# A change to a kernel

A Trainium2 kernel in raw Bass. Each change is traced through the code before it is run; then its result is given, and at the end why.

## The inputs

From the reference program:

~~~python
D_MODEL = 1024
BATCH = 1
SEQ = 1024
DEPTH = 2
DEC_BATCH = 8
DEC_SEQ = 8
PAST_LEN = 4096
PAGE_SIZE = 128
HEAD_DIM = 64
NSA_HEADS = 12
NSA_KV_HEADS = 2
NSA_GROUP = NSA_HEADS // NSA_KV_HEADS
NSA_WIDTH = NSA_HEADS * HEAD_DIM
NSA_KV_WIDTH = NSA_KV_HEADS * HEAD_DIM
CMP_BLOCK = 64
CMP_HIDDEN = 128
SLC_BLOCK = CMP_BLOCK
SLC_TOPN = 16
WINDOW = 512
Q_CHUNK = 64
FORCED_SCORE = 1e4
XATTN_HEADS = 4
XATTN_WIDTH = XATTN_HEADS * HEAD_DIM
N_MEM = 256
POOL_WINDOWS = (2, 4, 8, 16)
POOL_GROUPS = len(POOL_WINDOWS)
POOL_GROUP_DIM = 192
POOL_WIDTH = POOL_GROUPS * POOL_GROUP_DIM
POOL_STATE = max(POOL_WINDOWS) - 1
MIX_WIDTH = NSA_WIDTH + XATTN_WIDTH
NSA_IN_WIDTH = NSA_WIDTH + 6 * NSA_KV_WIDTH + 3 * NSA_HEADS + XATTN_WIDTH
POOL_IN_WIDTH = POOL_WIDTH + XATTN_WIDTH
D_FF = 2816
CONV_WIDTH = 3
REL_BUCKETS = 32
REL_MAX_DIST = 128
N_NSA_LAYERS = (DEPTH + 1) // 2
N_POOL_LAYERS = DEPTH // 2
EPS = 1e-6
NEG_INF = -1e30
kernel_name = 'nsa_pool_hybrid_decode_step'
~~~

The reference program's inputs, by name, type and shape:

~~~text
x_prompt: float32 [1, 1024, 1024]
x_sample: float32 [8, 8, 1024]
cache_nsa_kv: float32 [1, 320, 128, 4, 2, 64]
cache_nsa_win: float32 [1, 8, 512, 2, 2, 64]
cache_mem_kv: float32 [2, 8, 256, 2, 4, 64]
state_pool: float32 [1, 8, 15, 768]
state_ffn_conv: float32 [2, 8, 2, 5632]
page_table: int32 [8, 32]
mem_prompt: float32 [1, 256, 1024]
rel_bias: float32 [32, 12]
g_mix: float32 [2, 1024]
g_mem: float32 [2, 1024]
g_ffn: float32 [2, 1024]
w_in_nsa: float32 [1, 1024, 1828]
q_gain_nsa: float32 [1, 64]
k_gain_nsa: float32 [1, 64]
cmp_pos: float32 [1, 2, 64, 64]
cmp_w1: float32 [1, 2, 64, 64, 128]
cmp_b1: float32 [1, 2, 128]
cmp_w2: float32 [1, 2, 128, 64]
cmp_b2: float32 [1, 2, 64]
w_in_pool: float32 [1, 1024, 1024]
w_pool_grp: float32 [1, 4, 192, 192]
pool_scale: float32 [1, 768]
w_mem_kv: float32 [2, 1024, 512]
xq_gain: float32 [2, 64]
xk_gain: float32 [2, 64]
w_out: float32 [2, 1024, 1024]
w_up: float32 [2, 1024, 5632]
conv_w: float32 [2, 3, 5632]
conv_b: float32 [2, 5632]
w_down: float32 [2, 2816, 1024]
~~~

## The kernel

This version passes the check below. Parts that the changes do not touch are left out, as marked.

~~~python
from contextlib import ExitStack
import math
import numpy as np
import concourse.bass as bass
from concourse import mybir
F32 = mybir.dt.float32
F32R = mybir.dt.float32r
I32 = mybir.dt.int32
ALU = mybir.AluOpType
ACT = mybir.ActivationFunctionType
X = mybir.AxisListType.X
P = 128
D_MODEL = 1024
KC = D_MODEL // P
SEQ = 1024
# ... lines 16 to 24 left out
G, R = 2, 6
# ... lines 26 to 34 left out
XH = 4
NMEM = 256
DFF = 2816
FC = DFF // P
# ... lines 39 to 54 left out
KH = KC // 2
BLOCKS = 7
RING = 4
QUARTERS = 6
PAIRS = (3, 3, 3, 2)
SPACE = 3 * 2 * KC * P + 2 * KH * P + KH * P
ROWS_UP = KH * BLOCKS
EXT = 2 + TE + B * (2 + L)
Y_AT = -(-2 * EXT // 8) * 8
CHUNK = -(-TH // P)
UP_PLACE = (0, 1, 6, 3, 4, 2, 5)
DOWN_SLOTS = (8, 4, 5, 3, 2, 6, 7, 0, 1)
SUM_ORDER = (3, 4, 2, 6)
DOWN_ORDER = tuple(range(BLOCKS))
GATED_ORDER = (3, 2, 4, 6), (3, 4, 6, 2)
JOINT_PARTS = (0,)
Z_Q, Z_KS, Z_KW, Z_XQ, Z_KC, Z_VC, Z_VS, Z_VW, Z_GATE = 0, 6, 7, 8, 10, 11, 12, 13, 14
NZ = 15
NORMED = 10
WHOLE = NORMED + 2
def pairs(eng, n, body, between=None):
    if between:
        body(0, 0, 0)
        body(1, 0, 1)
        between()
    if n // 2:
        with eng.Fori(1 if between else 0, n // 2) as j:
            body(j * 2, j, 0)
            body(j * 2 + 1, j, 1)
    if n % 2:
        body(n - 1, n // 2, 0)
def rest_of_pairs(eng, n, body, done):
    if done == 0:
        pairs(eng, n, body)
    else:
        if done == 1:
            body(1, 0, 1)
        with eng.Fori(1, n // 2) as j:
            body(j * 2, j, 0)
            body(j * 2 + 1, j, 1)
        if n % 2:
            body(n - 1, n // 2, 0)
class Kernel:
    def __init__(self, nc, ctx, ins, outs):
        self.nc, self.ctx, self.ins, self.outs = nc, ctx, ins, outs
        self.made, self.at = 0, {}
        self.sems_of, self.sems = None, []
        self.cleared = []
    def sb(self, ctx, name, shape, dtype=F32):
        self.made += 1
# ... lines 105 to 110 stand in the diff
        for s in sems:
            self.nc.gpsimd.sem_clear(s)
        self.cleared = sems
    def sem(self, ctx, name):
        if self.sems_of is not ctx:
            self.sems_of, self.sems = ctx, []
            ctx.callback(self.retire, self.sems)
        self.made += 1
        self.sems.append(self.nc.alloc_semaphore(f"{name}_{self.made}"))
        return self.sems[-1]
def wait_apart(k, eng, sem, value):
    eng.wait_ge(sem, value)
    eng.sem_inc(k.passed, 1)
LOOKUP = 32
HELD = -(-T // (2 * (CB // 2) * G * 2))
def load_pages(k, sp, b, pages, dst, loaded):
    with sp.Fori(0, PAGES // LOOKUP) as i:
        _, found = k.nc.values_load_multi_w_load_instructions(
            k.cst["page_table"][0:1, bass.ds(b * PAGES + i * LOOKUP, LOOKUP)], engines=(mybir.EngineType.SP,),
            min_val=0, max_val=k.n_pages - 1, skip_runtime_bounds_check_because="VectorE clamped the table to the pages that exist")
        for x in range(LOOKUP):
            sp.dma_start(dst[:, bass.ds(i * LOOKUP + x, 1), :].rearrange("p a n -> p (a n)"), pages[found[x]]).then_inc(loaded, 16)
def load_some_pages(k, eng, kind, b, a, e, pages, dst, loaded):
    _, found = k.nc.values_load_multi_w_load_instructions(
        k.cst["page_table"][0:1, b * PAGES + a:b * PAGES + e], engines=(kind,), min_val=0, max_val=k.n_pages - 1,
        skip_runtime_bounds_check_because="VectorE clamped the table to the pages that exist")
    for x in range(a, e):
        eng.dma_start(dst[:, x, :], pages[found[x - a]]).then_inc(loaded, 16)
def bank_set(k, s):
    return k.ps[:, 3 * s:3 * s + 3, :].rearrange("p b n -> p (b n)")[:, 0:T]
def cut_set(k, s):
    return k.ps[:, CUTS * s:CUTS * s + CUTS, 0:CUT]
def in_cuts(ap):
    return ap.rearrange("p (b n) -> p b n", b=CUTS)
def with_banks(k, s, *aps):
    split = (CUTS - 1) * CUT
    full = [ap[:, 0:split].rearrange("p (b n) -> p b n", n=CUT) for ap in aps]
    return ((*full, cut_set(k, s)[:, 0:CUTS - 1, :]),
            (*(ap[:, split:TE] for ap in aps), cut_set(k, s)[:, CUTS - 1, 0:TE - split]))
def samples(ap):
    return ap[:, SEQ:TE].rearrange("p (b q) -> p b q", b=B)
def load_constants(k, octx, names):
    for n in names:
        k.cst[n] = k.sb(octx, n, CONSTANTS[n])
    with ExitStack() as ctx:
        loaded = k.sem(ctx, "constants_loaded")
        block = ctx.enter_context(k.nc.Block())
        @block.sync
        def _(sp):
            for n in names:
                sp.dma_start(k.cst[n][:], k.ins[n]).then_inc(loaded, 16)
            sp.wait_ge(loaded, 16 * len(names))
def bias_views(k, area):
    flat = area[:, :, :, :].rearrange("p a b n -> p (a b n)")
    used = [0]
    def take(shape):
        n = math.prod(shape)
        used[0] += n
        names = "abc"[:len(shape)]
        return flat[:, used[0] - n:used[0]].rearrange(f"p ({' '.join(names)}) -> p {' '.join(names)}", **dict(zip(names, shape)))
# ... lines 171 to 178 left out
    def __init__(self, k, ctx, x, out, gain, room, loaded=None):
# ... lines 180 to 201 left out
        for done, cols, src, after in ((self.tail_rooted, slice(SEQ, T), self.tail(), self.tail_summed),
                                       (self.rooted, slice(0, SEQ), self.body(), self.summed)):
# ... lines 204 to 260 left out
class Weights:
    def __init__(self, k, ctx, name, cols, over=None):
# ... lines 263 to 265 left out
        else:
            self.whole, self.high, self.low = (
                k.nc.alloc_sbuf_tensor_at(n, [P, 2, cols], kind, offset=k.at[over.name] + 8 * cols * i) for i, (n, kind) in enumerate(kinds))
# ... lines 269 to 318 left out
def project(k, name, w, w_src, n, terms, make_tokens, read, following=(), late_load=None, next_w=None, part_following=True, norm=None):
# ... lines 320 to 417 left out
def first_stage(k, ctx, w, x, x_loaded, parts, z, gain, clamped, rows_loaded):
# ... lines 419 to 424 left out
    def cut(t, at, shape):
        n = math.prod(shape)
        flat = t[:, :, :].rearrange("p a n -> p (a n)")[:, at:at + n]
        return flat.rearrange("p (a b) -> p a b", a=shape[0])
    def over(t, at, name, shape, kind):
        return nc.alloc_sbuf_tensor_at(name, [P, *shape], kind, offset=k.at[t.name] + 4 * at)
# ... lines 431 to 477 left out
    def keys_bank(layer, ch):
        return k.ps[:, 4 * layer + ch, 0:NMEM]
# ... lines 480 to 525 left out
    def _(pe):
# ... lines 527 to 537 left out
        def products(layer, i):
# ... lines 539 to 542 left out
            for ch in range(2):
                at = slice(ch * P, (ch + 1) * P)
                for n, (a, b) in enumerate(((wh, mh), (wh, ml), (wl, mh))):
                    pe.matmul(keys_bank(layer, ch), a[:, at], b, start=i == 0 and n == 0, stop=i == KC - 1 and n == 2)
# ... lines 547 to 691 left out
def front(k, z, zs, spare, comp_k, comp_v, w1, gates, rows_loaded):
# ... lines 693 to 702 left out
    with ExitStack() as ctx:
# ... lines 704 to 803 left out
        def _(pe):
# ... lines 805 to 820 left out
            def hidden_layer(b, between=()):
# ... lines 822 to 825 left out
                todo = list(between)
# ... lines 827 to 851 left out
            def own_move(x):
# ... lines 853 to 855 left out
                for lp in range(2):
                    src = z[:, Z_KC + kv, 0:SEQ].rearrange("p (n l) -> p l n", l=2)[:, lp, :]
                    last = pe.matmul(k.ps[lp * HD:(lp + 1) * HD, 7, :], c["ident"][:, g * HD:(g + 1) * HD], src, start=True, stop=True)
                last.then_inc(own_moved, 1)
            def turn_values(i):
                if i >= 2:
                    pe.wait_ge(values_copied, i - 1)
                for t in range(4):
                    at = (4 * (i % 2) + t) * P
                    last = pe.transpose(k.ps[:, 6 + i % 2, t * P:(t + 1) * P], z[:, Z_VS + i // 2, at:at + P], c["ident"][:, :])
# ... lines 866 to 870 left out
            for t in range(QT):
                last = pe.transpose(k.ps[:, 2 + 5 * (t // 4), (t % 4) * P:(t % 4 + 1) * P], z[:, Z_GATE, t * P:(t + 1) * P], c["ident"][:, :])
# ... lines 873 to 965 left out
                    at = PAGES // 2 + (m - 1) * 4
                    load_half(1, at, at + 4)
            act.wait_ge(head_summed, NORMED)
            act.activation(in_cuts(head_rstd), head_sums, ACT.Sqrt, bias=c["head_bias"][:, 0:1], scale=c["head_scale"][:, 0:1]).then_inc(head_rooted, 1)
            act.activation(z[:, Z_GATE, :], z[:, Z_GATE, :], ACT.Sigmoid).then_inc(gates_on, 1)
            act.wait_ge(head_inverted, 1)
            act.wait_ge(parts_cleared, 1)
            act.activation(rstd_parts[0:HN, 0, :], head_rstd, ACT.Copy).then_inc(head_rounded, 1)
            act.wait_ge(bias_ready, 1)
            for b in range(B):
                cols = QP if b < B - 1 else WIDE
                act.wait_ge(hidden, b + 1)
                if b >= 2:
                    act.wait_ge(mapped, b - 1)
                for kv in range(2):
                    last = act.activation(hid[:, b % 2, kv, 0:cols].rearrange("p (g a c) -> p a g c", g=G, c=2),
                                          hidden_bank(b, kv, cols).rearrange("p (a g c) -> p a g c", g=G, c=2), ACT.Gelu_apprx_tanh, bias=bias[:, kv:kv + 1])
                last.then_inc(active, 1)
                if b + 2 < B:
                    load_half(b + 2)
            act.wait_ge(summed, 1)
            act.activation(rms[:, :], key_sums, ACT.Sqrt, bias=c["norm_bias"][:, Z_KS:Z_KS + 1],
                           scale=c["norm_scale"][:, Z_KS:Z_KS + 1]).then_inc(rooted, 1)
def prompt_attention(k, z, gates, area, comp_k, comp_v, mix):
    nc, c = k.nc, k.cst
    WK = WINDOW + P
    CUTW = 3 * P
    NEAR = 2 * P
    SMALL = 4 * P
    RING = 3
    PERIODS = [(i, x) for i in range(R) for x in range(QT // 2)]
    NP = len(PERIODS)
    AHEAD = 3
    SB, TB = 4, 2
    units = [(i, t) for i, x in PERIODS for t in (x, QT - 1 - x)]
    UN = len(units)
    with ExitStack() as ctx:
        sel_small = k.sb(ctx, "logits_selected_small", [P, RING, G, SMALL])
        win_small = k.sb(ctx, "logits_window_small", [P, RING, G, SMALL])
        sel_large = k.sb(ctx, "logits_selected_large", [P, RING - 1, G, SEQ])
        win_large = k.sb(ctx, "logits_window_large", [P, RING - 1, G, WK])
        lc = k.sb(ctx, "logits_blocks", [P, 2 * RING, G, NCP])
        mx = k.sb(ctx, "maxima", [P, 2 * RING, G * 3, 3])
        nmx = k.sb(ctx, "negated_maxima", [P, 2 * RING, G * 3])
        sums = k.sb(ctx, "sums", [P, 2 * RING, G * 3])
        coef = k.sb(ctx, "coefficients", [P, 2 * RING, G * 3])
        pt = k.sb(ctx, "probs_turned", [P, 4, 512])
        flat_z = z[:, :, :].rearrange("p a n -> p (a n)")
        def thirds(zt):
            third = zt[:, Z_KC:Z_GATE, :].rearrange("p a n -> p (a n)")
# ... lines 1016 to 1027 stand in the diff
        tails_loaded = k.sem(ctx, "bias_tails_loaded")
        scored = k.sem(ctx, "scored")
# ... lines 1030 to 1035 stand in the diff
        valued = k.sem(ctx, "valued")
        placed = k.sem(ctx, "outputs_placed")
        block = ctx.enter_context(nc.Block())
        def slot(u):
            return u // 2 % RING * 2 + u % 2
        def selected(u):
            s = u // 2 % RING
            if u % 2 == 0:
                return sel_small[:, s, :, :]
            return sel_large[:, s, :, :] if s < RING - 1 else third_sel
        def window(u):
            s = u // 2 % RING
            if u % 2 == 0:
                return win_small[:, s, :, :]
            return win_large[:, s, :, :] if s < RING - 1 else third_win
        def to_turn(u, what):
            s = u // 2 % RING
            if what == "c":
                return turn_lc[:, slot(u), :, :]
            if u % 2 == 0:
                return (turn_sel_small if what == "s" else turn_win_small)[:, s, :, :]
            if s < RING - 1:
                return (turn_sel_large if what == "s" else turn_win_large)[:, s, :, :]
            return turn_third_sel if what == "s" else turn_third_win
        def widths(u):
            w = (units[u][1] + 1) * P
            return w, w if u % 2 == 0 else WK
        def group_list(u):
            t = units[u][1]
            first = 0 if u % 2 == 0 else t - 4
            every = [("s", y * P, y) for y in range(t + 1)]
            every += [("w", (y - first) * P, y) for y in range(first, t + 1)]
            every += [("c", 0, 0)]
            return [(u, every[y:y + 2]) for y in range(0, len(every), 2)]
        groups, ends = [], []
        for u in range(UN):
            groups += group_list(u)
            ends.append(len(groups))
        NGR = len(groups)
        NB = -(-NGR // 2)
        def phase_list(x):
            wl, ws = (QT - x) * P, (x + 1) * P
            first = wl - WK
            recent = ("large", ("keys", Z_KW, first, first + CUTW), [("edge", "w", 0, 0, P, 0), ("far", "w", P, P, CUTW - P, 1)])
            nearest = ("large", ("both", wl - NEAR, wl), [("near", "s", 0, wl - NEAR, NEAR, 2), ("near", "w", NEAR, CUTW, NEAR, 2)])
            oldest = min(CUTW, wl - NEAR) if x == 3 else {0: 2, 1: 1, 2: 2}[x] * P
            old = ("large", ("blocks", oldest), [("blocks", "c", 0, 0, NCP, 0), ("far", "s", NCP, 0, oldest, 0)])
            middle = [("large", ("keys", Z_KS, oldest, wl - NEAR), [("far", "s", 0, oldest, wl - NEAR - oldest, 1)])] if oldest < wl - NEAR else []
            def causal(branch, at):
                n = min(ws, NEAR)
                return [("near", branch, at + ws - n, ws - n, n, 0)] + ([("far", branch, at, 0, ws - n, 1)] if ws > n else [])
# ... lines 1087 to 1127 left out
        def _(pe):
# ... lines 1129 to 1137 left out
                return (flat_z[d, behind_blocks:behind_blocks + 2 * T].rearrange("p (s n) -> p s n", s=2)[:, :, 0:NCP + at[0]],
                        2 * (NCP + at[0]))
            def score(p, f):
                i, x = PERIODS[p]
                at = base[p] + f
                if at >= SB // G:
                    pe.wait_ge(taken, G * (at - SB // G + 1))
                query, what, _ = lists[p][f]
                t = x if query == "small" else QT - 1 - x
                for g in range(G):
                    d = group_rows(g)
                    keys, n = moving(d, what)
                    out_at = bank(at, g)[:, 0:n]
                    if "both" in what[0]:
                        out_at = out_at.rearrange("p (s n) -> p s n", s=2)
                    last = pe.matmul(out_at, z[d, i, t * P:(t + 1) * P], keys, start=True, stop=True)
                if f == 0 and x == 3:
                    for g in range(G):
                        d = group_rows(g)
                        last = pe.matmul(bank(at, g)[:, CUTW:CUTW + NCP], z[d, i, x * P:(x + 1) * P], flat_z[d, Z_KS * T - NCP:Z_KS * T], start=True, stop=True)
                last.then_inc(scored, 1)
            def turn(a):
                if a >= NGR:
                    return
                u, group = groups[a]
                if a == 0 or groups[a - 1][0] != u:
                    pe.wait_ge(scaled, u + 1)
                if a >= TB:
                    pe.wait_ge(copied, a - TB + 1)
                for y, (what, col, _) in enumerate(group):
                    src, w = to_turn(u, what), NCP if what == "c" else P
                    for g in range(G):
                        at_col = (2 * y + g) * P
                        last = pe.transpose(turned_bank(a)[0:w, at_col:at_col + P].bitcast(F32R), src[:, g, col:col + w], ident_r[:, :])
                last.then_inc(turned, 1)
            def values(a):
                if a >= NGR:
                    return
                u, group = groups[a]
                pe.wait_ge(copied, a + 1)
                first = a == 0 or groups[a - 1][0] != u
                if first and u >= 2:
                    pe.wait_ge(placed, u - 1)
                for y, (what, _, tile) in enumerate(group):
                    for g in range(G):
                        d = group_rows(g)
                        w, v = {"s": (P, k.vals[:, 0, tile, d]), "w": (P, k.vals[:, 1, tile, d]), "c": (NCP, comp_v[0:NCP, B, d])}[what]
                        last = pe.matmul(out(u)[d, :], v, pt[0:w, a % 4, (2 * y + g) * P:(2 * y + g + 1) * P],
                                         start=first and y == 0, stop=what == "c")
                if group[-1][0] == "c":
# ... lines 1188 to 1193 stand in the diff
                        score(p, f)
                turn(2 * j + 2)
                turn(2 * j + 3)
                if j >= 0:
                    for p, f in places.get(2 * j + 1, ()):
                        score(p, f)
                    values(2 * j)
                    values(2 * j + 1)
# ... lines 1202 to 1208 stand in the diff
            def far(h, n):
                return k.near_bias[:, h, 0:1].broadcast_to([P, n])
            def take(dst, src, bias, u, which, x):
                return dve.tensor_tensor_reduce(dst, src, bias, 1.0, LOWEST, ALU.add, ALU.max, mx[:, slot(u), which, x:x + 1])
            def blocks(u, at, g, col):
                i, t = units[u]
                return take(lc[:, slot(u), g, :], bank(at, g)[:, col:col + NCP], k.block_bias[:, i + g * R, 16 - 2 * t:32 - 2 * t], u, g * 3 + 2, 0)
            def lower(u):
                s = slot(u)
                dve.drain()
                dve.tensor_reduce(nmx[:, s, :], mx[:, s, :, :], X, ALU.max)
                dve.drain()
                dve.tensor_scalar(nmx[:, s, :], nmx[:, s, :], -1.0, None, ALU.mult)
                dve.drain()
                dve.tensor_tensor(lc[:, s, :, :], lc[:, s, :, :], nmx[:, s, 2:6:3].rearrange("p (g o) -> p g o", o=1).broadcast_to([P, G, NCP]),
                                  ALU.add).then_inc(biased, 1)
            def phase(p, f):
                at = base[p] + f
                small, large = 2 * p, 2 * p + 1
                i, x = PERIODS[p]
                dve.wait_ge(scored, at + 1)
                if f == 0:
                    if p == 2:
                        dve.wait_ge(rows_stored, 16)
                    if x < 2:
                        dve.memset(mx[:, slot(small), :, 1], LOWEST)
                        dve.drain()
                    elif x == 3:
                        dve.memset(mx[:, slot(large), 0:6:3, 1], LOWEST)
                        dve.drain()
                query, _, takes = lists[p][f]
                u = small if query == "small" else large
                for g in range(G):
                    h = i + g * R
                    b = bank(at, g)
                    for bias, branch, col, dst_at, n, piece in takes:
                        if bias == "blocks":
                            last = blocks(u, at, g, col)
                        else:
                            dst = selected(u) if branch == "s" else window(u)
                            add = {"near": near(h)[:, NEAR - n:NEAR] if n <= NEAR else None, "far": far(h, n), "edge": k.edge_bias[:, h, :]}[bias]
                            last = take(dst[:, g, dst_at:dst_at + n], b[:, col:col + n], add, u, g * 3 + (branch == "w"), piece)
                    if f == 0 and x == 3:
                        last = blocks(small, at, g, CUTW)
                    last.then_inc(taken, 1)
                if f + 1 < len(lists[p]) and query == "small" and lists[p][f + 1][0] == "large":
                    lower(small)
                elif f == len(lists[p]) - 1:
                    lower(large)
            def weigh(u):
# ... lines 1259 to 1380 left out
def sample_attention(k, octx, zs, comp_k, comp_v, mix, past, spare, past_spare, first, following):
# ... lines 1382 to 1394 left out
    with ExitStack() as ctx:
# ... lines 1396 to 1400 left out
        def in_spare(rows, *shape):
            at, used[0] = used[0], used[0] + math.prod(shape)
            names = "abc"[:len(shape)]
            return spare[0:rows, at:used[0]].rearrange(f"p ({' '.join(names)}) -> p {' '.join(names)}", **dict(zip(names, shape)))
# ... lines 1405 to 1485 left out
        def _(pe):
            w.start_pe(pe)
            ident = c["ident"]
            for _ in range(20):
                pe.transpose(k.ps[:, 7, 0:P], ident[:, :], ident[:, :])
# ... lines 1491 to 1500 left out
            for b in range(B):
                for v in range(2):
                    last = pe.transpose(k.ps[0:L, 4 + b // 2, (b % 2 * 2 + v) * P:(b % 2 * 2 + v + 1) * P], zs[:, Z_VS + v, of_sample(b)], ident[:, :])
# ... lines 1504 to 1510 left out
            for b in range(B):
                last = pe.transpose(k.ps[0:NCS, 3 * (b // 4), (b % 4) * ROWS:(b % 4 + 1) * ROWS], lc[:, b, :], ident[0:ROWS, 0:ROWS])
# ... lines 1513 to 1531 left out
            def turn(b, n):
# ... lines 1533 to 1538 left out
                for x, (what, col, w, _) in enumerate(turn_groups[n]):
                    src = ls[b % 2] if what == "s" else lw[0:ROWS, b % 2, :]
                    last = pe.transpose(k.ps[0:w, 4 + at % 2, x * ROWS:(x + 1) * ROWS], src[:, col:col + w], ident[0:ROWS, 0:ROWS])
# ... lines 1542 to 1560 left out
            def turn_back(b):
# ... lines 1562 to 1564 left out
                pe.transpose(k.ps[:, 3, 0:ROWS], os_[:, :], ident[0:ROWS, 0:ROWS]).then_inc(back, 1)
# ... lines 1566 to 1639 left out
        def _(dve):
# ... lines 1641 to 1660 left out
            for ch, add in ((0, k.row_tail[:, P:P + L]), (1, k.row_window[:, WINDOW:WIN])):
                dve.tensor_tensor(newl[:, :, ch, :], scores[:, :, ch, :], add.rearrange("p (o q) -> p o q", o=1).broadcast_to([ROWS, B, L]), ALU.add)
# ... lines 1663 to 1724 left out
                dve.reciprocal(cf[:, b, :], sums[:, b, :])
                dve.drain()
                dve.tensor_tensor(cf[:, b, 0:1], cf[:, b, 0:1], co[:, b, 2:3], ALU.mult)
                dve.tensor_tensor(cf[:, b, 1:2], cf[:, b, 1:2], co[:, b, 1:2], ALU.mult)
                dve.drain()
                dve.wait_ge(valued, b + 1)
                dve.scalar_tensor_tensor(out=os_[:, :], in0=outputs(b, 1), scalar=cf[:, b, 1:2], in1=oc[:, b, :], op0=ALU.mult, op1=ALU.add)
                dve.drain()
                dve.scalar_tensor_tensor(out=os_[:, :], in0=outputs(b, 0), scalar=cf[:, b, 0:1], in1=os_[:, :], op0=ALU.mult,
                                         op1=ALU.add).then_inc(combined, 1)
            def place(b):
                dve.wait_ge(back, b + 1)
                for g in range(G):
                    rows = slice(g * HD, (g + 1) * HD)
                    last = dve.tensor_copy(mix[rows, 0:R, SEQ + b * L:SEQ + (b + 1) * L],
                                           k.ps[rows, 3, g * GR:(g + 1) * GR].rearrange("p (r q) -> p r q", r=R))
                last.then_inc(placed, 1)
            for u in range(NS):
                take(0, u)
            for b in range(B):
                def ahead(u):
                    if b + 1 < B:
                        take(b + 1, u)
                copy(dve, b, 0)
                ahead(0)
                ahead(1)
                if b:
                    combine(b - 1)
                ahead(2)
                for n in range(2, NG):
                    if n % 2 == 0:
                        copy(dve, b, n)
                    if n == 6 and b:
                        place(b - 1)
                    ahead(n + 1)
            combine(B - 1)
            place(B - 1)
    w.finish_stage(0, following)
    return w
def memory_attention(k, layer, xq, mix_out, past=None, ahead=0, reload=None):
    nc, c = k.nc, k.cst
    NB4 = 4
    STEPS = QT + B // NB4
    with ExitStack() as ctx:
        keys = k.sb(ctx, "sample_mem_keys", [P, B, 2, NMEM])
        vals = k.sb(ctx, "sample_mem_values", [P, B, 2, 2 * P])
        qd = k.sb(ctx, "mem_queries_diagonal", [P, 2, B, XH, L])
        pr = k.sb(ctx, "mem_probs", [P, 2, XH * NMEM])
        mx = k.sb(ctx, "mem_maxima", [P, 2, XH])
        sums = k.sb(ctx, "mem_sums", [P, 2, XH])
# ... lines 1775 to 1781 stand in the diff
        exped = k.sem(ctx, "mem_exped")
        turned = k.sem(ctx, "mem_turned")
        first_copied = k.sem(ctx, "mem_first_half_copied")
        second_copied = k.sem(ctx, "mem_second_half_copied")
        valued = k.sem(ctx, "mem_valued")
        normed = k.sem(ctx, "mem_normed")
        back = k.sem(ctx, "mem_turned_back")
        stored = k.sem(ctx, "mem_mixed")
        reloaded = k.sem(ctx, "tokens_reloaded")
        block = ctx.enter_context(nc.Block())
        @block.sync
        def _(sp):
            sp.dma_start(keys[:], k.ins["cmem_k"][layer].rearrange("b p n -> p b n").rearrange("p b (c n) -> p b c n", c=2)).then_inc(loaded, 16)
            sp.dma_start(vals[:], k.ins["cmem_v"][layer].rearrange("b p n -> p b n").rearrange("p b (c n) -> p b c n", c=2)).then_inc(loaded, 16)
            for b in range(ahead):
                past.load(k, sp, b)
            if reload:
                sp.dma_start(reload[0][:], reload[1]).then_inc(reloaded, 16)
                sp.wait_ge(reloaded, 16)
        def score_view(n):
            return k.ps[:, 2 * (n % 2):2 * (n % 2) + 2, :].rearrange("p b n -> p (b n)")
        def head_at(y):
            return 2 * (y % 2) + y // 2
        def turns_before(n, x):
            return 2 * n + x if n <= QT else QT + n + x
        def halves_of(n):
            return 2 if n < QT else 1
        VALUES, BACK = 6, 7
        @block.tensor
        def _(pe):
            def score(n):
                if n >= STEPS:
                    return
                if n >= 2:
                    pe.wait_ge(exped, n - 1)
                sv = score_view(n)
                if n < QT:
                    for y in range(XH):
                        h = head_at(y)
                        rows = slice((h % 2) * HD, (h % 2 + 1) * HD)
                        last = pe.matmul(sv[:, y * NMEM:(y + 1) * NMEM], xq[rows, h // 2, n * P:(n + 1) * P],
                                         k.mem_k[rows, layer, h // 2, :], start=True, stop=True)
                else:
                    if n == QT:
                        pe.wait_ge(placed, 1)
                        pe.wait_ge(loaded, 32)
                    for x in range(NB4):
                        b = (n - QT) * NB4 + x
                        for ch in range(2):
                            last = pe.matmul(sv[32 * x:32 * x + 32, 0:NMEM], qd[:, ch, b, :, :].rearrange("p h q -> p (h q)"),
                                             keys[:, b, ch, :], start=ch == 0, stop=ch == 1)
                last.then_inc(scored, 1)
            def turn(n, x):
                if n >= STEPS or x >= halves_of(n):
                    return
                if x == 0:
                    pe.wait_ge(exped, n + 1)
                    if n >= 1:
                        pe.wait_ge(first_copied, n)
# ... lines 1841 to 1847 stand in the diff
                    return
                pe.wait_ge(first_copied if x == 0 else second_copied, n + 1)
                if x == 0 and n >= 1:
                    pe.wait_ge(normed, n)
                s = 2 * (n % 2) + x
                if n < QT:
                    for hh in range(2):
                        h = head_at(2 * x + hh)
                        for mt in range(2):
                            last = pe.matmul(k.ps[:, VALUES, h * HD:(h + 1) * HD], pt[:, s, (2 * hh + mt) * P:(2 * hh + mt + 1) * P],
                                             k.mem_v[:, layer, mt, h * HD:(h + 1) * HD], start=mt == 0, stop=mt == 1)
                else:
                    for xx in range(NB4):
                        b = (n - QT) * NB4 + xx
                        for mt in range(2):
                            last = pe.matmul(k.ps[32 * xx:32 * xx + 32, VALUES, 0:2 * P], pt[:, s, mt * P + 32 * xx:mt * P + 32 * xx + 32],
                                             vals[:, b, mt, :], start=mt == 0, stop=mt == 1)
                if x + 1 == halves_of(n):
                    last.then_inc(valued, 1)
            def turn_back(n):
                pe.wait_ge(normed, n + 1)
# ... lines 1869 to 1878 stand in the diff
            for n in range(STEPS):
                turn(n + 1, 0)
                values(n, 0)
                turn(n + 1, 1)
                if n >= 1:
                    turn_back(n - 1)
                values(n, 1)
                score(n + 3)
            turn_back(STEPS - 1)
        @block.vector
        def _(dve):
            def maximum(n):
                if n >= STEPS:
                    return
                dve.wait_ge(scored, n + 1)
                heads = XH if n < QT else 1
                if n >= 2:
                    dve.wait_ge(exped, n - 1)
                dve.tensor_reduce(mx[:, n % 2, 0:heads], score_view(n)[:, 0:heads * NMEM].rearrange("p (h n) -> p h n", h=heads), X, ALU.max)
                dve.drain()
                dve.tensor_scalar(mx[:, n % 2, 0:heads], mx[:, n % 2, 0:heads], -1.0, None, ALU.mult).then_inc(maxed, 1)
            def copy_first(n):
                if n >= STEPS:
                    return
                heads, w = (XH, 512) if n < QT else (1, 2 * P)
                dve.wait_ge(exped, n + 1)
                dve.reciprocal(rs[:, n % 4, 0:heads], sums[:, n % 2, 0:heads])
                dve.wait_ge(turned, turns_before(n, 0) + 1)
                if n >= 2:
                    dve.wait_ge(valued, n - 1)
                dve.tensor_copy(pt[:, 2 * (n % 2), 0:w], k.ps[:, 4, 0:w]).then_inc(first_copied, 1)
            def norm(n):
                dve.wait_ge(valued, n + 1)
                if n >= 2:
                    dve.wait_ge(back, n - 1)
                dve.drain()
                if n < QT:
                    dve.tensor_tensor(o[:, n % 2, :].rearrange("p (a b d) -> p a b d", a=2, b=2), k.ps[:, VALUES, 0:2 * P].rearrange("p (a b d) -> p a b d", a=2, b=2),
# ... lines 1917 to 1922 stand in the diff
            dve.drain()
            for h in range(XH):
                rows = slice((h % 2) * HD, (h % 2 + 1) * HD)
                dve.tensor_copy(qd[rows, h // 2, :, h, :], samples(xq[rows, h // 2, :]))
            dve.drain().then_inc(placed, 1)
            copy_first(0)
            maximum(2)
            for n in range(STEPS):
                copy_first(n + 1)
                norm(n)
                maximum(n + 3)
        @block.scalar
        def _(act):
            def place(n):
                act.wait_ge(back, n + 1)
                if n < QT:
                    last = act.activation(mix_out[:, :, n * P:(n + 1) * P], k.ps[:, BACK, 0:2 * P].rearrange("p (c n) -> p c n", c=2), ACT.Copy)
                else:
                    for h in range(XH):
                        rows = slice((h % 2) * HD, (h % 2 + 1) * HD)
                        src = k.ps[rows, BACK, (h // 2) * P:(h // 2 + 1) * P].rearrange("p (b h q) -> p b h q", b=NB4, h=XH)[:, :, h, :]
                        b0 = (n - QT) * NB4
                        last = act.activation(samples(mix_out[rows, h // 2, :])[:, b0:b0 + NB4, :], src, ACT.Copy)
                last.then_inc(stored, 1)
            def exponentials(n):
                if n >= STEPS:
                    return
                heads = XH if n < QT else 1
                act.wait_ge(maxed, n + 1)
                if n >= 2:
                    act.wait_ge(turned, turns_before(n - 1, 0))
                    act.wait_ge(first_copied, n - 1)
                for h in range(heads):
                    last = act.activation(pr[:, n % 2, h * NMEM:(h + 1) * NMEM], score_view(n)[:, h * NMEM:(h + 1) * NMEM],
                                          ACT.Exp, bias=mx[:, n % 2, h:h + 1], accum_out=sums[:, n % 2, h:h + 1])
                last.then_inc(exped, 1)
            def copy_second(n):
                if n >= QT:
                    return
                act.wait_ge(turned, turns_before(n, 1) + 1)
                if n >= 2:
                    act.wait_ge(valued, n - 1)
                act.activation(pt[:, 2 * (n % 2) + 1, :], k.ps[:, 5, :], ACT.Copy).then_inc(second_copied, 1)
            exponentials(0)
            exponentials(1)
            copy_second(0)
            for n in range(STEPS):
                exponentials(n + 2)
                copy_second(n + 1)
                if n >= 1:
                    place(n - 1)
            place(STEPS - 1)
def pooled_input(k, w, w_src, x, x_saved, mix, xn, following):
# ... lines 1976 to 1985 left out
    with ExitStack() as ctx:
# ... lines 1987 to 1995 left out
        at = [0]
# ... lines 1997 to 2034 left out
        def windows(ch):
            return (POOLW[ch],) if ch < groups else POOLW[2 * (ch - groups):2 * (ch - groups) + 2]
# ... lines 2037 to 2079 left out
        def _(pe):
# ... lines 2081 to 2085 left out
            def group(n):
# ... lines 2087 to 2095 left out
                for y, ch in enumerate(of):
                    ph, pl = parts_of(order.index(ch))
# ... lines 2098 to 2138 left out
        def _(dve):
# ... lines 2140 to 2158 left out
            def sums(n):
                ch = order[n]
                widths = windows(ch)
# ... lines 2162 to 2174 left out
                dve.tensor_tensor(cp[:, PST:PST + 16], cp[:, PST:PST + 16], c["pool_counts"][:, ch, :], ALU.mult)
                dve.drain()
                share = c["pool_share"][:, ch:ch + 1]
# ... lines 2178 to 2220 left out
        def _(act):
# ... lines 2222 to 2238 left out
            for n, ch in enumerate(order):
# ... lines 2240 to 2242 left out
                act.activation(es[:, :, 0:PST], state[:, ch, :].rearrange("p (b n) -> p b n", b=B), ACT.Copy).then_inc(state_placed, 1)
                act.wait_ge(placed, n + 1)
                act.wait_ge(state_placed, n + 1)
                act.activation(tails[:, ch, 0:PST], ep[:, SEQ:EP], ACT.Copy)
                act.activation(tails[:, ch, PST:].rearrange("p (b n) -> p b n", b=B), es[:, :, L:ES], ACT.Copy).then_inc(tailed, 1)
# ... lines 2248 to 2266 left out
class FeedForwardSpace:
    def __init__(self, k, ctx, layer, space, x):
        self.k, self.layer, self.x = k, layer, x
        self.gain = k.cst["g_ffn"][:, layer, :]
        at = k.nc.sbuf_base
        def place(name, shape, kind=F32, offset=None):
            nonlocal at
            t = k.nc.alloc_sbuf_tensor_at(f"{name}_{layer}", [P, *shape], kind, offset=at if offset is None else offset)
            if offset is None:
                at += -(-4 * math.prod(shape) // 32) * 32
# ... lines 2277 to 2283 left out
        at = max(at, self.arena_at + 4 * 2 * max(PAIRS) * TE)
# ... lines 2285 to 2290 left out
        self.ring_high = place("weight_blocks_high", [RING, KH * P], F32R, offset=space_at + 2 * 4 * KC * P)
        self.ring_low = place("weight_blocks_low", [RING, KH * P], F32R, offset=space_at + 4 * 4 * KC * P)
        self.total = place("weight_sum", [KH * P], offset=space_at + 7 * 4 * KC * P)
        self.more_quarters = place("weight_quarters_more", [2, KH * P], offset=k.at[space.name] + 6 * 4 * KC * P)
        self.raw = place("tokens_unsplit", [ROWS_UP, TH], offset=self.tl_at)
# ... lines 2296 to 2298 left out
        self.sum_of_squares = place("sum_of_squares", [2, TH], offset=sums_at)[:, :, :]
# ... lines 2300 to 2347 left out
def feed_forward(k, layer, f, w, x, space, following=(), next_w=None, result=None, saved=None):
# ... lines 2349 to 2355 left out
    with ExitStack() as ctx:
        def over(name, at, shape, kind=F32):
            return nc.alloc_sbuf_tensor_at(f"{name}_{layer}", [P, *shape], kind, offset=at)
# ... lines 2359 to 2377 left out
        made = k.sem(ctx, "token_sums_made")
# ... lines 2379 to 2698 left out
        def _(act):
# ... lines 2700 to 2716 left out
            def round_sum(j):
                act.wait_ge(made, SUM_ORDER.index(j) + 1)
# ... lines 2719 to 2739 left out
            def edges(q, av):
                ch = q + av * FC
                products = ext[:, av, 2 + SEQ:2 + TE].rearrange("p (b q) -> p b q", b=B)
                es = ext[:, av, 2 + TE:EXT].rearrange("p (b n) -> p b n", b=B)
                act.activation(es[:, :, 0:2], conv_state[:, ch, :].rearrange("p (b n) -> p b n", b=B), ACT.Copy)
                act.activation(es[:, :, 2:2 + L], products, ACT.Copy)
                act.activation(tails[:, ch, 0:2], ext[:, av, SEQ:SEQ + 2], ACT.Copy)
                act.activation(tails[:, ch, 2:].rearrange("p (b n) -> p b n", b=B), products[:, :, L - 2:L], ACT.Copy)
            def tap(q, av):
                ch = q + av * FC
# ... lines 2750 to 2756 left out
                else:
                    act.wait_ge(made, 4)
                    act.wait_ge(up_split, 1)
                edges(q, av)
                act.activation(y[:, av, :], ext[:, av, 2:2 + TE], ACT.Identity, bias=conv_b[:, ch:ch + 1],
                               scale=conv_w[:, 2, ch:ch + 1]).then_inc(tapped, 1)
# ... lines 2763 to 2846 left out
        def _(dve):
# ... lines 2848 to 2854 left out
            for h in range(2):
                dve.tensor_tensor(spread[:, h, 0:full].rearrange("p (a n) -> p a n", n=P),
                                  c["ident"][:, :].rearrange("p (o n) -> p o n", o=1).broadcast_to([P, CHUNK - 1, P]),
                                  root[:, h, 0:CHUNK - 1].rearrange("p (a o) -> p a o", o=1).broadcast_to([P, CHUNK - 1, P]), ALU.mult)
                dve.tensor_scalar(spread[:, h, full:TH], c["ident"][:, 0:TH - full], root[:, h, CHUNK - 1:CHUNK], None, ALU.mult).then_inc(inverted, 1)
# ... lines 2860 to 2901 left out
            difference(x1, x2, x1, made)
            dve.tensor_tensor(x2, x4, x2, ALU.subtract).then_inc(made, 1)
            wait_product(dve, 0, 5)
            difference(t2_raw, x4, x1, made)
            difference(x3, x3, t2_raw, made)
# ... lines 2907 to 3030 left out
CONSTANTS = dict(
    page_table=[1, B * PAGES],
    ident=[P, P], ones=[P, P], halves=[P, P], edge_mask=[P, P], block_mask=[P, 32],
# ... lines 3034 to 3053 left out
        k.ps = ctx.enter_context(nc.psum_tensor("banks", [P, 8, 512], F32))
# ... lines 3055 to 3135 left out
    at = np.concatenate([g * PG + np.arange(P) for g in groups] + [g * PG + np.arange(P, PG) for g in groups])
    return at, np.array(POOLW)[at // PG]
def shape_constants():
    f = np.float32
    eye = np.eye(P, dtype=f)
    out = dict(ident=eye, ones=np.ones((P, P), f), halves=np.kron(np.eye(2), np.ones((HD, HD))).astype(f))
# ... lines 3142 to 3182 left out
def lay_out(a):
# ... lines 3184 to 3186 left out
    def chunks(w, cols=None, m=P, kchunks=None):
        kk = w.shape[0] // P
        return con(w.reshape(kk, P, -1, m).transpose(2, 1, 0, 3).reshape(-1, P, kk * m))
    def feature(g):
        return con(g.reshape(g.shape[0], -1, P).transpose(2, 0, 1))
# ... lines 3192 to 3242 left out
    n = cache.shape[0]
# ... lines 3244 to 3257 left out
def kernel(**inputs):
# ... lines 3259 to 3263 left out
    ins = {n: nc.dram_tensor(f"in_{n}", v.shape, mybir.dt.from_np(v.dtype), kind="ExternalInput").ap() for n, v in arrays.items()}
    outs = {n: nc.dram_tensor(f"out_{n}", s, F32, kind="ExternalOutput").ap() for n, s in _OUTS.items()}
    decoder(nc, ins, outs, a["cache_nsa_kv"].shape[1])
# ... lines 3267 to 3270 left out
    at = {s: c - Z_KS for s, c in enumerate((Z_KC, Z_VC, Z_KS, Z_VS, Z_KW, Z_VW))}
# ... lines 3272 to 3286 left out
~~~

## The check

Each version is built for the chip and then run in the instruction-level simulator with its race detector on. The run must end, and the outputs must be finite and agree with the reference within bounds. A version can fail by a data race, a semaphore race, a deadlock, NaN or inf, wrong values, a read of memory that it has not written, or a refusal by the build. The simulator fills memory that was never written with NaN and refuses most reads of bytes that still belong to an earlier tile.

## Change 1, to the kernel above

~~~diff
--- before.py
+++ after.py
@@ -105,6 +105,9 @@
         t = ctx.enter_context(self.nc.sbuf_tensor(f"{name}_{self.made}", shape, dtype))
         self.at[t.name] = self.nc.sbuf_base - 4 * math.prod(shape[1:])
         return t
+    def moved_by_bits(self, name, t):
+        self.made += 1
+        return self.nc.alloc_sbuf_tensor_at(f"{name}_to_turn_{self.made}", list(t.shape), F32R, offset=self.at[t.name])
     def retire(self, sems):
         for s in self.cleared:
             self.nc.release_semaphore(s)
@@ -1016,12 +1019,10 @@
             return (third[:, 0:G * SEQ].rearrange("p (g n) -> p g n", g=G),
                     third[:, G * SEQ:G * (SEQ + WK)].rearrange("p (g n) -> p g n", g=G))
         third_sel, third_win = thirds(z)
-        def moved_by_bits(name, t):
-            return nc.alloc_sbuf_tensor_at(name + "_to_turn", list(t.shape), F32R, offset=k.at[t.name])
         turn_sel_small, turn_win_small, turn_sel_large, turn_win_large, turn_lc = (
-            moved_by_bits(name, t) for name, t in (("selected_small", sel_small), ("window_small", win_small), ("selected_large", sel_large),
+            k.moved_by_bits(name, t) for name, t in (("selected_small", sel_small), ("window_small", win_small), ("selected_large", sel_large),
                                                    ("window_large", win_large), ("blocks", lc)))
-        turn_third_sel, turn_third_win = thirds(moved_by_bits("z", z))
+        turn_third_sel, turn_third_win = thirds(k.moved_by_bits("z", z))
         ident_r = k.sb(ctx, "ident_rounded", [P, P], F32R)
         rows_stored = k.sem(ctx, "rows_stored")
         stored = k.sem(ctx, "windows_stored")
@@ -1030,6 +1031,7 @@
         taken = k.sem(ctx, "scores_taken")
         biased = k.sem(ctx, "biased")
         exped = k.sem(ctx, "exped")
+        ident_rounded = k.sem(ctx, "identity_rounded")
         scaled = k.sem(ctx, "probs_scaled")
         turned = k.sem(ctx, "turned")
         copied = k.sem(ctx, "turned_copied")
@@ -1188,6 +1190,7 @@
                     last.then_inc(valued, 1)
             for p, f in [(0, f) for f in range(len(lists[0]))] + [(1, f) for f in range(AHEAD)]:
                 score(p, f)
+            pe.wait_ge(ident_rounded, 1)
             for j in range(-1, NB):
                 if j >= 0:
                     for p, f in places.get(2 * j, ()):
@@ -1202,7 +1205,7 @@
         @block.vector
         def _(dve):
             dve.memset(mx[:], LOWEST)
-            dve.tensor_copy(ident_r[:, :], c["ident"][:, :])
+            dve.tensor_copy(ident_r[:, :], c["ident"][:, :]).then_inc(ident_rounded, 1)
             dve.drain()
             def near(h):
                 return k.near_bias[:, h, :]
@@ -1775,7 +1778,10 @@
         rs = k.sb(ctx, "mem_rsums", [P, 4, XH])
         pt = k.sb(ctx, "mem_probs_turned", [P, 4, 512])
         o = k.sb(ctx, "mem_out", [P, 2, 2 * P])
+        turn_pr, turn_o = (k.moved_by_bits(name, t) for name, t in (("mem_probs", pr), ("mem_out", o)))
+        ident_r = k.sb(ctx, "ident_rounded", [P, P], F32R)
         loaded = k.sem(ctx, "mem_rows_loaded")
+        ident_rounded = k.sem(ctx, "mem_identity_rounded")
         placed = k.sem(ctx, "mem_queries_placed")
         scored = k.sem(ctx, "mem_scored")
         maxed = k.sem(ctx, "mem_maxed")
@@ -1841,7 +1847,7 @@
                 elif n >= 1:
                     pe.wait_ge(second_copied, n)
                 for y in range(4 if n < QT else 2):
-                    last = pe.transpose(k.ps[:, 4 + x, y * P:(y + 1) * P], pr[:, n % 2, (4 * x + y) * P:(4 * x + y + 1) * P], c["ident"][:, :])
+                    last = pe.transpose(k.ps[:, 4 + x, y * P:(y + 1) * P].bitcast(F32R), turn_pr[:, n % 2, (4 * x + y) * P:(4 * x + y + 1) * P], ident_r[:, :])
                 last.then_inc(turned, 1)
             def values(n, x):
                 if x >= halves_of(n):
@@ -1869,10 +1875,11 @@
                 if n >= 1:
                     pe.wait_ge(stored, n)
                 for ch in range(2):
-                    last = pe.transpose(k.ps[:, BACK, ch * P:(ch + 1) * P], o[:, n % 2, ch * P:(ch + 1) * P], c["ident"][:, :])
+                    last = pe.transpose(k.ps[:, BACK, ch * P:(ch + 1) * P].bitcast(F32R), turn_o[:, n % 2, ch * P:(ch + 1) * P], ident_r[:, :])
                 last.then_inc(back, 1)
             score(0)
             score(1)
+            pe.wait_ge(ident_rounded, 1)
             turn(0, 0)
             turn(0, 1)
             score(2)
@@ -1917,6 +1924,7 @@
                                       rs[:, n % 4, :].rearrange("p (b a o) -> p a b o", a=2, o=1).broadcast_to([P, 2, 2, HD]), ALU.mult).then_inc(normed, 1)
                 else:
                     dve.tensor_scalar(o[:, n % 2, :], k.ps[:, VALUES, 0:2 * P], rs[:, n % 4, 0:1], None, ALU.mult).then_inc(normed, 1)
+            dve.tensor_copy(ident_r[:, :], c["ident"][:, :]).then_inc(ident_rounded, 1)
             maximum(0)
             maximum(1)
             dve.memset(qd[:], 0.0)
~~~

### Trace

1. The diff, hunk by hunk.
- `Kernel.moved_by_bits` is new: it bumps `made` and places an F32R tensor at `self.at[t.name]`.
- `prompt_attention`: the local helper goes, and five views plus the `z` view come from `k.moved_by_bits`.
- New semaphore `identity_rounded` there; PE waits for 1 after the opening scores; the VectorE copy into `ident_r` increments it.
- `memory_attention`: new views `turn_pr` and `turn_o`, new `ident_r` [128,128] F32R, new semaphore `mem_identity_rounded`.
- `turn`: output in banks 4 and 5 bitcast to F32R, source `turn_pr`, identity `ident_r`. `turn_back`: the same in bank 7 with `turn_o`.
- PE waits after `score(1)`; VectorE copies the identity before `maximum(0)`.

2. Do the view addresses hold? `sb` sets `self.at[t.name] = self.nc.sbuf_base - 4 * math.prod(shape[1:])`. For `pr` that is base − 4·2·1024 = base − 8192. For `o` it is base − 4·2·256 = base − 2048. The keys are the tensors' own names, and both tensors came from `k.sb`. The small tensors between them are 32 bytes (`mx`, `sums`) and 64 bytes (`rs`), multiples of 32, so padding to that unit shifts nothing. Each view has the shape and the 4-byte element of its original, so index for index it names the same bytes.

3. Do the names collide across the two layers? Every call bumps `self.made` and puts it in the name, and `ident_rounded` goes through `sb`, which numbers it also. In `prompt_attention` the removed helper had used `nc` and `k.at`; the method uses `self.nc` and `self.at`, and `k` is the `Kernel`. No call to the removed helper shows in the printed lines. Names are distinct.

4. Who writes `ident_r` in `memory_attention` before PE reads it? VectorE: `dve.tensor_copy(ident_r[:, :], c["ident"][:, :]).then_inc(ident_rounded, 1)`, which rounds into an F32R output; 0 and 1 survive. The increment sits on the producing instruction, so it means completion. PE runs `score(0)`, `score(1)`, then `pe.wait_ge(ident_rounded, 1)`, then `turn(0, 0)`. Every `turn` and every `turn_back` stands later on the same PE queue. One increment serves one wait value and nothing else touches the semaphore. The second layer allocates a fresh one. Ordered.

5. Can the wait form a cycle? VectorE's copy is its first instruction and has no wait. `score(0)` and `score(1)` have no waits because `n >= 2` is false and `n < QT`. After the copy, `maximum(0)` waits for `scored` 1, which PE raises before its new wait. No cycle. In `prompt_attention` the increment follows only `dve.memset(mx[:], LOWEST)`. The opening scores wait on `taken`, for example `at = 2` waits for 2·(2−2+1) = 2. VectorE gives those in `phase`, and PE has already issued the phases it depends on. The new wait itself needs only the unconditional copy, so adding it after the scores blocks nothing that VectorE needs for the copy.

6. Is `turn_pr` read after `pr` is complete? ScalarE writes `pr[:, n % 2, h * NMEM:(h + 1) * NMEM]` in F32, last one `.then_inc(exped, 1)`; PE waits `exped >= n+1` at x = 0. First trip n = 0: columns 0 to 511 in `turn(0,0)`, 512 to 1023 in `turn(0,1)`, all four heads written. At n = 2, ScalarE rewrites slot 0 after `turned >= turns_before(1, 0)` = 2, which is `turn(0,0)` and `turn(0,1)`. At n = 8, `heads = 1`, columns 0 to 255 are written and y runs over 2 blocks of 128, so columns 0 to 255 are read. Before rewriting slot 1 for n = 9, ScalarE waits for `turns_before(8, 0)` = 16, which covers tile 7's two turns. The aliasing does not alter these waits, and they cover the same bytes.

7. Are all rows filled for the sample tiles? Each of four samples fills rows `32 * x` to `32 * x + 32` of bank `2 * (n % 2)`, together 128 rows. `qd[:, ch, b, :, :]` has XH·L = 4·8 = 32 columns. The transposes therefore meet no unwritten row. `o` is then normalised on all 128 rows, columns 0 to 255.

8. Is `turn_o` ordered? `norm(n)` writes `o[:, n % 2, :]` and increments `normed`; `turn_back(n)` waits `normed >= n+1`. Slot reuse at n = 2 waits `back >= 1`. At n = 9 the rewrite waits `back >= 8`, so tile 7's turn is done. The writes to bank 7 still wait `stored >= n`, and those to banks 4 and 5 still wait on `first_copied` and `second_copied`. Readers keep reading `k.ps` as F32 over the same bytes, so no bank gains an unordered access.

9. Are the operands legal? Output F32R, source F32R, identity F32R: dtypes agree, and the PSUM page of the Trainium skill has a transpose write the input dtype uncast. The output is 4 bytes per element, so its narrow-element pairing hazard does not arise. `c["ident"]` is F32 and not mixed in. Operands span 128 partitions starting at 0, and the slices are 512 bytes within one bank. `prompt_attention` already makes a transpose of F32R view, `ident_r` and bitcast output.

10. Could rounding spoil values? The source is written as F32 and read by its bits. A transpose mode moves elements uncast, so no product is rounded; `pt` is copied as F32 and the value matmuls are unchanged. Whether the simulator truncates F32R here is not stated by the Trainium skill; a truncation would touch probabilities and averaged values only, a small relative error.

11. Space: `ident_r` adds 512 bytes per partition in `memory_attention`; the views reuse bytes. The surrounding total depends on lines left out, so it cannot be formed. In `prompt_attention` nothing grows.

12. Neighbours on VectorE: after the new copy, `maximum(0)` touches `mx` and PSUM only, so no missing drain between them. In the prompt the following `dve.drain()` stays. Retirement of semaphores stays after the block; the new one joins the same list.

13. Weighing: no fault follows from the printed lines. The riskiest new access is PE's first read of `ident_r` in `turn(0, 0)`, closed by `pe.wait_ge(ident_rounded, 1)`; next is the `turn_pr` alias, closed by `exped`. Residual doubt lies in space and F32R handling. The forecast is a pass.

Verdict before the run: it passes the check (chance of passing: 86 in 100).

### Result

The version passed the check. It also gave the right result on a Trainium2 chip.

## Why change 1 passed

A near version read memory that it had not written, or went out of bounds:

~~~text
RuntimeError: Attempt to read data for sbuf tensor ident_to_turn_144_3976 (id: 82) accessed memory that's potentially conflicting with
  - ident_5 (line 105, 
~~~

From that version to this one:

~~~diff
--- before.py
+++ after.py
@@ -1024,5 +1024,5 @@
                                                    ("window_large", win_large), ("blocks", lc)))
         turn_third_sel, turn_third_win = thirds(k.moved_by_bits("z", z))
-        ident_r = k.moved_by_bits("ident", c["ident"])
+        ident_r = k.sb(ctx, "ident_rounded", [P, P], F32R)
         rows_stored = k.sem(ctx, "rows_stored")
         stored = k.sem(ctx, "windows_stored")
@@ -1032,4 +1032,5 @@
         biased = k.sem(ctx, "biased")
         exped = k.sem(ctx, "exped")
+        ident_rounded = k.sem(ctx, "identity_rounded")
         scaled = k.sem(ctx, "probs_scaled")
         turned = k.sem(ctx, "turned")
@@ -1190,4 +1191,5 @@
             for p, f in [(0, f) for f in range(len(lists[0]))] + [(1, f) for f in range(AHEAD)]:
                 score(p, f)
+            pe.wait_ge(ident_rounded, 1)
             for j in range(-1, NB):
                 if j >= 0:
@@ -1204,4 +1206,5 @@
         def _(dve):
             dve.memset(mx[:], LOWEST)
+            dve.tensor_copy(ident_r[:, :], c["ident"][:, :]).then_inc(ident_rounded, 1)
             dve.drain()
             def near(h):
@@ -1776,6 +1779,8 @@
         pt = k.sb(ctx, "mem_probs_turned", [P, 4, 512])
         o = k.sb(ctx, "mem_out", [P, 2, 2 * P])
-        turn_pr, turn_o, ident_r = (k.moved_by_bits(name, t) for name, t in (("mem_probs", pr), ("mem_out", o), ("ident", c["ident"])))
+        turn_pr, turn_o = (k.moved_by_bits(name, t) for name, t in (("mem_probs", pr), ("mem_out", o)))
+        ident_r = k.sb(ctx, "ident_rounded", [P, P], F32R)
         loaded = k.sem(ctx, "mem_rows_loaded")
+        ident_rounded = k.sem(ctx, "mem_identity_rounded")
         placed = k.sem(ctx, "mem_queries_placed")
         scored = k.sem(ctx, "mem_scored")
@@ -1875,4 +1880,5 @@
             score(0)
             score(1)
+            pe.wait_ge(ident_rounded, 1)
             turn(0, 0)
             turn(0, 1)
@@ -1919,4 +1925,5 @@
                 else:
                     dve.tensor_scalar(o[:, n % 2, :], k.ps[:, VALUES, 0:2 * P], rs[:, n % 4, 0:1], None, ALU.mult).then_inc(normed, 1)
+            dve.tensor_copy(ident_r[:, :], c["ident"][:, :]).then_inc(ident_rounded, 1)
             maximum(0)
             maximum(1)
~~~

The easiest break was the identity read in the F32R transposes. The near version had `ident_r = k.moved_by_bits("ident", c["ident"])`, and in `memory_attention` likewise: an F32R view placed over a constant that had been filled by DMA under its own name. The message says a read of `ident_to_turn_144` met bytes "potentially conflicting with" `ident_5`; that the reader was a transpose is likely, since the message stops before naming the instruction, and which of the two functions it was is not shown.

This version gives `ident_r` bytes of its own, `k.sb(ctx, "ident_rounded", [P, P], F32R)`, fills them by `dve.tensor_copy(ident_r[:, :], c["ident"][:, :]).then_inc(ident_rounded, 1)` and holds PE with `pe.wait_ge(ident_rounded, 1)`. So the bytes are written under the name that reads them, before the read.

The views `turn_pr` and `turn_o` remain and passed. Their bytes are written, through `pr` and `o`, after the views are placed; the identity's were written before. Whether this difference decides is not shown. The deciding rule, that the simulator refuses most reads of bytes still belonging to another tensor, comes from the check and the message. Order for the kept views comes from `exped` and `normed`. No chip run of the near version is shown.

The trace in hindsight. The forecast was right. Step 4 decided it: it found the writer of `ident_r`, its increment and PE's wait, exactly what the near version lacked. Recounted: 8192 and 2048 bytes, 512 more for `ident_r`, waits of 2 at n = 2 and 16 at n = 9, `back >= 8` at n = 9.

The gap: steps 2 and 6 close the views by address and semaphore, and never ask whether bytes written under one name may be read under another, the rule that stopped the near version. Step 10 left F32R handling open and step 11 the space total, which rests on left-out lines; the pass in the simulator and on the chip settles both for these inputs.

To carry over. When a second tensor is placed over an existing one to change its dtype, ask under which name the bytes were written, not only whether addresses and semaphores agree.
